# A change to a kernel

A Trainium2 kernel in raw Bass for eight cores. Each change is traced through the code before it is run; then its result is given, and at the end why.

## The inputs

From the reference program:

~~~python
D_MODEL = 1024
BATCH = 4
SEQ = 8192
DEPTH = 1
CHUNK = 64
MIX_WIDTH = D_MODEL
CONV_WIDTH = MIX_WIDTH // 2
CONV_GROUPS = 8
CONV_K = 3
GMLP_WIDTH = MIX_WIDTH - CONV_WIDTH
GMLP_HEADS = 8
GMLP_HEAD_DIM = GMLP_WIDTH // GMLP_HEADS
GMLP_BLOCK = 128
D_FF = 4 * D_MODEL
IN_PROJ = 3 * CONV_WIDTH + 2 * GMLP_WIDTH
EPS = 1e-6
kernel_name = "hybrid_conv_gmlp_parallel_block"
def setup_inputs(seed: int = 0) -> dict:
    key = jax.random.key(seed)
    ks = jax.random.split(key, 16)
    f32 = jnp.float32
    nrm = lambda k, shape, scale: (jax.random.normal(k, shape, f32) * scale)
    return {
        "x": jax.random.normal(ks[0], (BATCH, SEQ, D_MODEL), f32),
        "norm1_g": 1.0 + nrm(ks[1], (DEPTH, D_MODEL), 0.02),
        "w_in": nrm(ks[2], (DEPTH, D_MODEL, IN_PROJ), D_MODEL ** -0.5),
        "conv_w": nrm(ks[3], (DEPTH, CONV_WIDTH, CONV_K), CONV_K ** -0.5),
        "gmlp_ln_g": 1.0 + nrm(ks[4], (DEPTH, GMLP_WIDTH), 0.02),
        "gmlp_ln_b": nrm(ks[5], (DEPTH, GMLP_WIDTH), 0.02),
        "gmlp_ws": nrm(ks[6], (DEPTH, GMLP_HEADS, GMLP_BLOCK, GMLP_BLOCK), GMLP_BLOCK ** -0.5),
        "gmlp_bs": 1.0 + nrm(ks[7], (DEPTH, GMLP_HEADS, GMLP_BLOCK), 0.02),
        "out_norm_conv_g": 1.0 + nrm(ks[8], (DEPTH, CONV_WIDTH), 0.02),
        "out_norm_gmlp_g": 1.0 + nrm(ks[9], (DEPTH, GMLP_WIDTH), 0.02),
        "w_out": nrm(ks[10], (DEPTH, MIX_WIDTH, D_MODEL), MIX_WIDTH ** -0.5),
        "norm2_g": 1.0 + nrm(ks[11], (DEPTH, D_MODEL), 0.02),
        "w_up": nrm(ks[12], (DEPTH, D_MODEL, D_FF), D_MODEL ** -0.5),
        "w_down": nrm(ks[13], (DEPTH, D_FF, D_MODEL), D_FF ** -0.5),
        "final_g": 1.0 + nrm(ks[14], (D_MODEL,), 0.02),
    }
~~~

## The kernel

This version passes the check below. Parts that the changes do not touch are left out, as marked.

~~~python
import contextlib
import itertools
import numpy as np
import concourse.bass as bass
import concourse.mybir as mybir
from concourse.bass_utils import run_bass_kernel_spmd
F32 = mybir.dt.float32
BF16 = mybir.dt.bfloat16
ALU = mybir.AluOpType
AF = mybir.ActivationFunctionType
NCORES = 8
D = 1024
# ... lines 13 to 15 left out
MT = 512
# ... lines 17 to 28 left out
    def wait_ge(self, sem, value):
        if value > self.had.get(id(sem), 0):
            self.e.wait_ge(sem, value)
            self.had[id(sem)] = value
def step(work, n=1):
    for _ in itertools.islice(work, n):
        pass
def sum_counts():
    order = [("ya", 0), ("yb", 0), ("n2", 0), ("n2", 1), ("n1", 2), ("fn", 0)]
    for g in range(1, NGRP):
        a, b = 2 * g, 2 * g + 1
        order += [("n1", b), ("ya", a), ("yb", a), ("ya", b), ("yb", b), ("n2", a), ("n2", b), ("fn", a - 1)]
        if g < NGRP - 1:
            order.append(("n1", a + 2))
# ... lines 43 to 49 left out
def root_counts():
    order = []
    for g in range(NGRP):
        a, b = 2 * g, 2 * g + 1
        order += [("ya", a), ("yb", a), ("ya", b), ("yb", b)]
# ... lines 55 to 59 left out
def build_program():
# ... lines 61 to 84 left out
    with es:
# ... lines 86 to 89 left out
        X = [sb(f"X{i}", [128, 8, MT], F32) for i in range(3)]
# ... lines 91 to 100 left out
        YA = sb("YA", [128, 4, MT], F32)
# ... lines 102 to 114 left out
        LNS = sb("LNS", [128, 3, 4], F32)
        LNM = sb("LNM", [128, 4, 2], F32)
# ... lines 117 to 152 left out
        s_lns = sem("v_sums")
        s_lnm = sem("v_variance")
        s_lnr = sem("v_rstd")
        s_lnb = sem("v_bias")
# ... lines 157 to 165 left out
        s_yn = [sem(f"yn_done{h}") for h in range(2)]
# ... lines 167 to 171 left out
        s_dv = sem("dve_own")
# ... lines 173 to 175 left out
        def ybuf(m, which):
            if m < 2 and which == "b":
                return X[2][:, 4 * m:4 * m + 4, :]
            return YA if (m == 0 or (m > 1 and which == "a")) else YB
# ... lines 180 to 193 left out
        def yn_value(m, which, c):
            return 8 * (m // 2) + (4 if which == "b" else 0) + c + 1
        def at_value(m, p, fc):
            return 32 * (m // 2) + 8 * p + fc + 1
        def root_unused(q, i):
            for (k, m), j in ROOTS.items():
                if j == i - 2 and k == "fn":
                    q.wait_ge(s_fn, 8 * m + 8)
                elif j == i - 2 and k[0] == "y":
                    q.wait_ge(s_yn[m % 2], yn_value(m, k[1], 3))
# ... lines 204 to 207 left out
        def _(e):
# ... lines 209 to 242 left out
            def stat(key, m):
                i, _sq, ad, n = SUMS[key, m]
                ps, done = take((key, m), SB)
                q.wait_ge(s_ad, ad + n - 1)
                ones = ONESE if n == 4 else ONESD
                e.matmul(ps[:, :], lhsT=ones[:, :], rhs=SSUM[i % 2][:, :], start=True, stop=True).then_inc(done, 1)
            def stat_le(m):
                if m < 2:
                    q.wait_ge(s_ss, m + 1)
                    src = SSUM[m]
                else:
                    src = SSUM[SUMS["n1", m][0] % 2]
                ps, done = take(("le", m), SB)
                for t in range(4):
                    ins = e.matmul(ps[:, HW * t:HW * (t + 1)], lhsT=src[:, 128 * t:128 * (t + 1)],
                                   rhs=ONESD[:, 0:HW], start=True, stop=True)
                ins.then_inc(done, 1)
# ... lines 260 to 269 left out
            def v_tile(m, ts, between=None):
                g, hm = m // 2, m % 2
                for t in ts:
                    if between:
                        between(t)
                    ps, done = take(("v", m, t))
                    for k in range(8):
                        wait_ht(m, False, k)
                        if t == 0 and k == 0 and g > 0:
                            q.wait_ge(s_wvp, 16 * g)
                        ins = e.matmul(ps[:, :], lhsT=HT[:, hm, k, t * 128:(t + 1) * 128], rhs=RING[0][:, k, 512:1024],
                                       start=k == 0, stop=k == 7)
                    ins.then_inc(done, 1)
            def conv_part(m, c, which):
                g, hm = m // 2, m % 2
                slot, off, qq = {"C": (1, 512, 2 + c // 2), "X": (0, 0, c // 2), "B": (1, 0, c // 2)}[which]
                ps, done = take((which, m, c))
# ... lines 287 to 302 left out
            def conv_pair(m, cs):
                for which in "XC":
                    for c in cs:
                        conv_part(m, c, which)
# ... lines 307 to 310 left out
            def su(m, c):
                g, hm = m // 2, m % 2
                vh = vhat(m)
                ps, done = take(("S", m, c))
                q.wait_ge(s_vh, 4 * m + 4)
                q.wait_ge(s_wsr, 1)
                for t in range(4):
                    for hh in range(2):
                        h = 2 * c + hh
                        ins = e.matmul(ps[64 * hh:64 * hh + 64, t * 128:(t + 1) * 128], lhsT=vh[:, t, h * 64:(h + 1) * 64],
                                       rhs=WST[:, h, :], start=True, stop=True)
                ins.then_inc(done, 1)
                ps, done = take(("U", m, c))
                wait_w(2, g, (c // 2,))
                project(ps[:, :], done, lambda k: RING[2][:, k, c * 128:(c + 1) * 128], lambda k: HT[:, hm, k, :], range(8))
            def y_stat_pe(m, which):
                ps, done = take(("y" + which, m), SB)
                for c in range(4):
                    q.wait_ge(s_pq, 16 + (4 if which == "b" else 0) + c + 1)
                    ins = e.matmul(ps[:, :], lhsT=ONESE[:, :], rhs=VH[:, c, :], start=c == 0, stop=c == 3)
                ins.then_inc(done, 1)
            def out_part(m, dc, es_, ps, done):
                q.wait_ge(s_yn[m % 2], yn_value(m, "b" if es_[-1] > 3 else "a", 3))
                project(ps[:, :], done, lambda k: RING[3][:, k, dc * 128:(dc + 1) * 128],
                        lambda k: ATY[:, (m % 2) * 8 + k, :], es_)
            def out_proj(m, stats):
                wait_w(3, m // 2, ())
                four = [take(("out", m, dc)) for dc in range(4)]
                for dc in range(4):
                    out_part(m, dc, range(0, 4), *four[dc])
                for dc in range(8):
                    if dc in stats:
                        stats[dc]()
                    if dc < 4:
                        out_part(m, dc, range(4, 8), *four[dc])
                    else:
                        out_part(m, dc, range(8), *take(("out", m, dc)))
            def up(m, p, stats=()):
                hm = m % 2
                for fc in range(8):
                    if fc in stats:
                        stats[fc]()
                    ps, done = take(("up", m, p, fc))
                    wait_w(4 + 2 * p, m // 2, range(4))
                    for k in range(8):
                        wait_ht(m, True, k)
                        ins = e.matmul(ps[:, :], lhsT=RING[(4 + 2 * p) % 4][:, k, fc * 128:(fc + 1) * 128],
                                       rhs=HT[:, hm, k, :], start=k == 0, stop=k == 7)
                    ins.then_inc(done, 1)
# ... lines 360 to 379 left out
            ss = take(("n1", 0), SB)
# ... lines 381 to 395 left out
            for k in range(8):
# ... lines 397 to 402 left out
                if k == 2:
                    stat_le(0)
# ... lines 405 to 410 left out
            v_tile(1, (3,))
            ss = take(("n1", 1), SB)
            for c in range(8):
                first_stat(1, c, ss)
            conv_part(0, 0, "X")
            conv_part(0, 1, "X")
            conv_part(0, 0, "C")
            stat_le(1)
            conv_part(0, 1, "C")
# ... lines 420 to 430 left out
            ins.then_inc(bdone, 1)
            for c in range(4):
                su(0, c)
            conv_part(1, 2, "X")
            conv_part(1, 3, "X")
            stat("ya", 0)
            conv_part(1, 2, "C")
            conv_part(1, 3, "C")
            stat("yb", 0)
            conv_part(1, 2, "B")
            conv_part(1, 3, "B")
            for c in range(4):
                su(1, c)
            for g in range(NGRP):
                a, b = 2 * g, 2 * g + 1
                last = g == NGRP - 1
                if g > 0:
                    v_tile(a, range(4))
# ... lines 449 to 475 stand in the diff
                        elif p == 1 and g > 0:
                            up(b, 1, {2: lambda: stat("fn", a - 1)})
                        else:
                            up(b, p)
                        if p == 2 and not last:
                            down(a, p, stats={2: lambda: stat("n1", a + 2), 4: lambda: stat_le(a + 2)})
                        else:
                            down(a, p)
                        down(b, p)
                        continue
                    down(a, p, close=True)
                    up(b, p, {2: lambda: stat("fn", a)})
                    if not last:
                        down(b, p, close=True)
            b, slot = NMT - 1, (5 + 6) % 4
            for hf in range(2):
                lo = hf * HM
                def tail_part(dc, ks, ps, done):
# ... lines 494 to 500 left out
                if hf == 1:
                    tp, tdone = take(("ts", 0), SB)
# ... lines 503 to 508 left out
            tp, tdone = take(("ts", 1), SB)
# ... lines 510 to 514 left out
        def _(e):
            q = Queue(e)
            own = [0]
            def mark(ins):
                ins.then_inc(s_dv, 1)
                own[0] += 1
                return own[0]
# ... lines 522 to 528 left out
            def adds(key, m):
                i, sq, ad, n = SUMS[key, m]
                acc = SACC[i % 2]
                for c in range(1, n):
                    q.wait_ge(s_sq, sq + c + 1)
                    j = ad + c - 1
                    if c > 1:
                        q.wait_ge(s_ad, j)
                    if c < n - 1:
                        dst = acc
                    else:
                        dst = SSUM[i % 2]
                        before = [k for k, v in SUMS.items() if v[0] == i - 2]
                        for k in before:
                            b, u = U[("le", k[1]) if k[0] == "n1" else k]
                            q.wait_ge(full[b], u)
                        if i < 2:
                            b, u = U["le", i]
                            q.wait_ge(full[b], u)
                    e.tensor_tensor(out=dst[:, :], in0=acc[:, :], in1=SQF[j % 2][:, :], op=ALU.add).then_inc(s_ad, 1)
                    yield
            def y_root(m, which):
                ps, done = landed(("y" + which, m))
                r = RS[ROOTS["y" + which, m] % 2]
                root_unused(q, ROOTS["y" + which, m])
                e.scalar_tensor_tensor(out=r[:, :], in0=MS[m % 2][:, :], scalar=EPS, in1=ps[:, :], op0=ALU.mult,
                                       op1=ALU.add).then_inc(done, 1)
            def y_scale(m, which):
                src = ybuf(m, which)
                gb, eb = (GCONV, 0) if which == "a" else (GGM, 4)
                i = ROOTS["y" + which, m]
                for c in range(4):
                    q.wait_ge(s_rs, i + 1)
                    e.scalar_tensor_tensor(out=ATY[:, (m % 2) * 8 + eb + c, :], in0=src[:, c, :], scalar=pcol(gb, c),
                                           in1=RS[i % 2][:, :], op0=ALU.mult, op1=ALU.mult).then_inc(s_yn[m % 2], 1)
                    yield
            def final_scale(m):
                i = ROOTS["fn", m]
                for k in range(8):
                    q.wait_ge(s_rs, i + 1)
                    e.scalar_tensor_tensor(out=X[m % 3][:, k, :], in0=X[m % 3][:, k, :], scalar=pcol(GF, k),
                                           in1=RS[i % 2][:, :], op0=ALU.mult, op1=ALU.mult).then_inc(s_fn, 1)
                    yield
            def ln_eps(m):
                ps, done = landed(("le", m))
                v = ps[:, 0:4 * HW].rearrange("p (t j) -> p t j", t=4)
                if m > 1:
# ... lines 576 to 596 stand in the diff
            def v_bias(m, u):
                ts = slice(2 * u, 2 * u + 2)
                q.wait_ge(s_lnr, 2 * m + u + 1)
                e.scalar_tensor_tensor(out=LNB[:, ts], in0=LNM[:, ts, 0], scalar=-1.0, in1=LNR[:, ts], op0=ALU.mult,
                                       op1=ALU.mult).then_inc(s_lnb, 1)
            def v_bn(m, t):
                ps, done = landed(("v", m, t))
                if m > 0:
                    q.wait_ge(s_dv, own[0])
                w = mark(e.bn_stats(out=BNS[:, t, :], in_=ps[:, :]))
                return w
            def v_bn2(m, t, w):
                q.wait_ge(s_dv, w)
                if m > 0:
                    q.wait_ge(s_lnb, t // 2 + 1)
                mark(e.bn_aggr(out=LNM[:, t, :], in_=BNS[:, t, :]))
            zs = [0]
            z_read = []
# ... lines 615 to 623 left out
            def conv_c(m, c):
                i = take_rl()
                rl_read[i] = ("X", m, c)
                ps, done = landed(("C", m, c))
                q.wait_ge(s_r2, m + 1)
                e.tensor_tensor(out=RL[i][:, :], in0=ps[:, :], in1=R2[m % 2][:, :], op=ALU.mult).then_inc(done, 1)
                return i
            def conv_x(m, c, i):
                z = zs[0]
                zs[0] += 1
                zb = Z[z % 2]
                if z > 1:
                    q.wait_ge(s_tap, z - 1)
                    q.wait_ge(s_dv, z_read[z - 2])
                ps, done = landed(("X", m, c))
                read_before(("C", m, c))
                e.tensor_tensor(out=zb[:, 2:2 + MT], in0=ps[:, :], in1=RL[i][:, :], op=ALU.mult).then_inc(done, 1)
                return z
            def conv_join(m, c, z):
                zb = Z[z % 2]
                q.wait_ge(s_dv, tail_of[c])
                w = mark(e.tensor_copy(out=zb[:, 0:2], in_=ZT[:, c, :]))
                q.wait_ge(s_dv, w)
                read_before(("X", m, c))
                tail_of[c] = mark(e.tensor_copy(out=ZT[:, c, :], in_=zb[:, MT:MT + 2]))
                return w
            def conv_taps(m, c, z, joined):
                zb, y = Z[z % 2], ybuf(m, "a")
                w = joined
                q.wait_ge(s_tap, z + 1)
                for tap in (1, 0):
                    q.wait_ge(s_dv, w)
                    w = mark(e.scalar_tensor_tensor(out=y[:, c, :], in0=zb[:, tap:tap + MT], scalar=pcol(CW, 3 * c + tap),
                                                    in1=y[:, c, :], op0=ALU.mult, op1=ALU.add))
                z_read.append(w)
                return w
            def conv_b(m, c, w):
                y = ybuf(m, "a")
# ... lines 662 to 675 stand in the diff
                if m == 0:
                    hc = cs[0] // 2
                    ps, done = landed(("hz", hc))
                    v = ps[:, 0:4 * HW].rearrange("p (c j) -> p c j", c=2)
                    q.wait_ge(s_ch, hc + 1)
                    e.tensor_tensor(out=ZH[:, 2 * hc:2 * hc + 2, :], in0=v[:, :, HW:2 * HW], in1=CH[:, 2 * hc:2 * hc + 2, :],
                                    op=ALU.mult).then_inc(done, 1)
                    read_before(("hz", hc))
                    w = mark(e.tensor_copy(out=ZT[:, 2 * hc:2 * hc + 2, :], in_=ZH[:, 2 * hc:2 * hc + 2, HW - 2:HW]))
                    for c in cs:
                        tail_of[c] = w
                ww = [conv_join(m, c, z) for c, z in zip(cs, zz)]
                step(work, n)
                ww = [conv_taps(m, c, z, w) for c, z, w in zip(cs, zz, ww)]
                for c, w in zip(cs, ww):
                    conv_b(m, c, w)
            def su(m, c, work=(), n=0):
                i = take_rl()
                rl_read[i] = ("U", m, c)
                y = ybuf(m, "b")
                ps, done = landed(("S", m, c))
                bias = BIAS[:, c, :].unsqueeze(1).broadcast_to([128, 4, 128])
                e.scalar_tensor_tensor(out=RL[i][:, :].rearrange("p (t i) -> p t i", t=4),
                                       in0=ps[:, :].rearrange("p (t i) -> p t i", t=4), scalar=pcol(GLN, c), in1=bias,
                                       op0=ALU.mult, op1=ALU.add).then_inc(done, 1)
                step(work, n and 1)
                ps, done = landed(("U", m, c))
                read_before(("S", m, c))
                e.tensor_tensor(out=y[:, c, :], in0=ps[:, :], in1=RL[i][:, :], op=ALU.mult).then_inc(done, 1)
                step(work, n - 1 if n else 0)
            added = {}
            def add_x(key, m, dc):
                ps, done = landed(key)
                if (m, dc) in added:
                    read_before(added[m, dc])
                added[m, dc] = key
                e.tensor_tensor(out=X[m % 3][:, dc, :], in0=ps[:, :], in1=X[m % 3][:, dc, :], op=ALU.add).then_inc(done, 1)
            def out_proj(m, work, n):
                for dc in range(8):
                    add_x(("out", m, dc), m, dc)
                    step(work, n)
            ups = [0]
            def up(m, p, work=(), skip=0):
                hm = m % 2
                for fc in range(8):
                    r = ups[0]
                    ups[0] += 1
                    if r >= 4:
                        was = relu_order[r - 4]
                        q.wait_ge(s_at[was[0] % 2], at_value(*was))
                    relu_order.append((m, p, fc))
                    if r % 4 in rl_read:
                        read_before(rl_read.pop(r % 4))
                    ps, done = landed(("up", m, p, fc))
                    q.wait_ge(s_rsf, m + 1)
                    e.scalar_tensor_tensor(out=RL[r % 4][:, :], in0=ps[:, :], scalar=0.0, in1=RSF[hm][:, :], op0=ALU.max,
                                           op1=ALU.mult).then_inc(done, 1)
                    if fc >= skip:
                        step(work)
            relu_order = []
            def down(m, p, work=(), skip=0):
                for dc in range(8):
                    add_x(("dn", m, p, dc), m, dc)
# ... lines 739 to 745 left out
            def cast_wv(k):
                q.wait_ge(s_wvl[k // 2], 16)
                e.tensor_copy(out=RING[0][:, k, 512:1024], in_=X[2][:, k, :]).then_inc(s_wv, 1)
            def gain(m, k):
                q.wait_ge(s_x[m][k // 2], 16)
                e.tensor_scalar(out=HT[:, m, k, :], in0=X[m][:, k, :], scalar1=pcol(G1, k), scalar2=None,
                                op0=ALU.mult).then_inc(s_htd, 1)
# ... lines 753 to 765 left out
            w1 = v_bn(0, 1)
            v_bn2(0, 0, w0)
            gain(1, 5)
            v_bn2(0, 1, w1)
# ... lines 770 to 782 left out
            def halo(k):
                q.wait_ge(s_hr, 1)
                e.scalar_tensor_tensor(out=HH[:, k, :], in0=XH[:, k, :], scalar=pcol(G1, k), in1=RSH, op0=ALU.mult,
                                       op1=ALU.mult).then_inc(s_hh, 1)
            w1 = v_bn(1, 1)
# ... lines 788 to 791 left out
            v_bn2(1, 1, w1)
# ... lines 793 to 805 left out
            ya0 = adds("ya", 0)
            conv_pair(1, (0, 1), ya0, 1)
            q.wait_ge(s_wst[0], 16)
            w = mark(e.tensor_copy(out=WST[:, 0:4, :], in_=WSF[0]))
            q.wait_ge(s_wst[1], 16)
            w = mark(e.tensor_copy(out=WST[:, 4:8, :], in_=WSF[1]))
            q.wait_ge(s_dv, w)
# ... lines 813 to 815 left out
            for c in range(4):
                ps, done = landed(("bias",))
                ins = e.scalar_tensor_tensor(out=BIAS[:, c, :], in0=ps[:, 128 * c:128 * (c + 1)], scalar=pcol(BLN, c),
                                             in1=BIAS[:, c, :], op0=ALU.mult, op1=ALU.add)
                if c < 3:
                    w = mark(ins)
                else:
                    ins.then_inc(done, 1)
            q.wait_ge(s_dv, w)
            read_before(("bias",))
            su(0, 0)
            su(0, 1)
            su(0, 2, ya0, 1)
            su(0, 3)
            step(ya0, 2)
            yb0 = adds("yb", 0)
            step(yb0, 2)
            y_root(0, "a")
            step(yb0, 1)
            early = itertools.chain(y_scale(0, "a"))
            ii = [conv_c(1, c) for c in (2, 3)]
            zz = [conv_x(1, c, i) for c, i in zip((2, 3), ii)]
            ww = [conv_join(1, c, z) for c, z in zip((2, 3), zz)]
            step(early, 1)
            ww0 = conv_taps(1, 2, zz[0], ww[0])
            step(early, 1)
            ww1 = conv_taps(1, 3, zz[1], ww[1])
            conv_b(1, 2, ww0)
            conv_b(1, 3, ww1)
            step(early, 2)
            y_root(0, "b")
            early = itertools.chain(y_scale(0, "b"))
            for c in range(4):
                su(1, c, early, 1)
            step(early, 4)
            for g in range(NGRP):
# ... lines 852 to 895 stand in the diff
                work = y_scale(b, "a")
                add_x(("out", a, 4), a, 4)
                step(work, 2)
                add_x(("out", a, 5), a, 5)
                step(work, 2)
                y_root(b, "b")
                add_x(("out", a, 6), a, 6)
                add_x(("out", a, 7), a, 7)
                step(y_scale(b, "b"), 4)
                work = adds("n2", a)
                out_proj(b, work, 1)
                work = adds("n2", b)
                up(a, 0, work, 1)
                up(b, 0)
                down(a, 0)
                down(b, 0)
                work = adds("fn", a - 1) if g > 0 else iter(())
                up(a, 1, work, 1)
                up(b, 1)
# ... lines 915 to 917 left out
                work = adds("n1", a + 2) if not last else iter(())
                up(a, 2)
                up(b, 2, work, 1)
# ... lines 921 to 924 left out
                up(a, 3)
                work = adds("fn", a)
                down(a, 3, work, 2)
                up(b, 3, work)
# ... lines 929 to 934 left out
            for hf in range(2):
                lo, hi = hf * HM, (hf + 1) * HM
                for dc in range(8):
                    ps, done = landed(("tl", hf, dc))
                    read_before(added[b, dc])
                    e.tensor_tensor(out=X[b % 3][:, dc, lo:hi], in0=ps[:, 0:HM], in1=X[b % 3][:, dc, lo:hi],
                                    op=ALU.add).then_inc(done, 1)
                for k in range(8) if hf == 1 else ():
                    q.wait_ge(s_rs, ROOTS["t", 0] + 1)
                    read_before(("tl", 0, k))
                    e.scalar_tensor_tensor(out=X[b % 3][:, k, 0:HM], in0=X[b % 3][:, k, 0:HM], scalar=pcol(GF, k),
                                           in1=RS[ROOTS["t", 0] % 2][:, 0:HM], op0=ALU.mult, op1=ALU.mult).then_inc(s_tf, 1)
            for k in range(8):
                q.wait_ge(s_rs, ROOTS["t", 1] + 1)
                read_before(("tl", 1, k))
                e.scalar_tensor_tensor(out=X[b % 3][:, k, HM:MT], in0=X[b % 3][:, k, HM:MT], scalar=pcol(GF, k),
                                       in1=RS[ROOTS["t", 1] % 2][:, 0:HM], op0=ALU.mult, op1=ALU.mult).then_inc(s_tf, 1)
        @block.scalar
        def _(e):
            q = Queue(e)
            own = [0]
            def mark(ins):
                ins.then_inc(s_ac, 1)
                own[0] += 1
                return own[0]
# ... lines 960 to 982 left out
            def y_squares(m, which):
                return squares("y" + which, m, ybuf(m, which),
                               lambda c: read_before(("B" if which == "a" else "U", m, c)))
            def x_landed(m):
                return lambda c: q.wait_ge(s_x[m % 3][c // 2], x_value(m))
            def n1_root(m):
                hm = m % 2
                ps, done = landed(("n1", m))
                w = mark(e.activation(out=R2[hm][:, :], in_=ps[:, :], func=AF.Ln, bias=EPST[:, :], scale=1.0))
                if m < 2:
                    e.activation(out=SSUM[m][:, :], in_=ps[:, :], func=AF.Identity).then_inc(s_ss, 1)
                e.activation(out=MS[hm][:, :], in_=ps[:, :], func=AF.Identity, bias=EPST[:, :], scale=1.0).then_inc(done, 1)
                q.wait_ge(s_ac, w)
                e.activation(out=R2[hm][:, :], in_=R2[hm][:, :], func=AF.Exp, scale=-1.0).then_inc(s_r2, 1)
            def y_root(m, which):
                r = RS[ROOTS["y" + which, m] % 2]
                read_before(("y" + which, m))
                w = mark(e.activation(out=r[:, :], in_=r[:, :], func=AF.Ln))
                q.wait_ge(s_ac, w)
                e.activation(out=r[:, :], in_=r[:, :], func=AF.Exp, scale=-0.5).then_inc(s_rs, 1)
# ... lines 1003 to 1010 left out
            def n2_root(m):
                r = RSF[m % 2]
                ps, done = landed(("n2", m))
                e.activation(out=r[:, :], in_=ps[:, :], func=AF.Ln, bias=EPST[:, :], scale=1.0).then_inc(done, 1)
                read_before(("n2", m))
                e.activation(out=r[:, :], in_=r[:, :], func=AF.Exp, scale=-0.5).then_inc(s_rsf, 1)
            def gain(m, base, k):
                e.activation(out=HT[:, m % 2, k, :], in_=X[m % 3][:, k, :], func=AF.Identity,
                             scale=pcol(base, k)).then_inc(s_hta[m % 2], 1)
            def gains1(m):
                for k in range(8):
                    q.wait_ge(s_x[m % 3][k // 2], x_value(m))
                    landed(("up", m - 2, 3, 7))
# ... lines 1024 to 1031 left out
            def v_root(m, u):
                ts = slice(2 * u, 2 * u + 2)
                q.wait_ge(s_lnm, 2 * m + u + 1)
                w = mark(e.activation(out=LNR[:, ts], in_=LNM[:, ts, 1], func=AF.Ln))
                q.wait_ge(s_ac, w)
                e.activation(out=LNR[:, ts], in_=LNR[:, ts], func=AF.Exp, scale=-0.5).then_inc(s_lnr, 1)
            def v_norm(m, t):
                ps, done = landed(("v", m, t))
                q.wait_ge(s_lnb, 2 * m + t // 2 + 1)
                vn[0] += 1
                w = 4 * m + t + 1
                ins = e.activation(out=vhat(m)[:, t, :], in_=ps[:, :], func=AF.Identity, bias=LNB[:, t:t + 1],
                                   scale=LNR[:, t:t + 1])
                ins.then_inc(done, 1)
            vn = [0]
            def v_done():
                e.activation(out=LNS[:, 2, 0:1], in_=EPST[:, :], func=AF.Identity).then_inc(s_vh, 4)
            def v_sums(m, t):
                ps, done = landed(("v", m, t))
                vh = vhat(m)
                if t == 0:
                    q.wait_ge(s_lnm, 2 * m)
                w = e.activation(out=vh[:, t, :], in_=ps[:, :], func=AF.Identity, accum_out=LNS[:, 0, t:t + 1])
                w.then_inc(s_lns, 1)
                q.wait_ge(s_lns, 8 * (m - 2) + 2 * t + 1)
                w = e.activation(out=vh[:, t, :], in_=ps[:, :], func=AF.Square, accum_out=LNS[:, 1, t:t + 1])
                w.then_inc(s_lns, 1)
            def tap(m, c):
                read_before(("X", m, c))
                e.activation(out=ybuf(m, "a")[:, c, :], in_=Z[zs[0] % 2][:, 2:2 + MT], func=AF.Identity,
                             scale=pcol(CW, 3 * c + 2)).then_inc(s_tap, 1)
                zs[0] += 1
            zs = [0]
            ups = [0]
            def relu2(m, p, work=(), n=0, roots=None):
                hm = m % 2
                for fc in range(8):
                    if roots and fc in roots:
                        roots[fc]()
                    r = ups[0]
                    ups[0] += 1
                    read_before(("up", m, p, fc))
                    if p > 0:
                        landed(("dn", m, p - 1, 7))
                    else:
                        landed(("out", m, 7))
                    e.activation(out=ATY[:, hm * 8 + fc, :], in_=RL[r % 4][:, :], func=AF.Square).then_inc(s_at[hm], 1)
                    step(work, n)
            for j in range(4):
                e.dma_start(out=X[2][:, 2 * j:2 * j + 2, :], in_=wv[:, 2 * j:2 * j + 2, :]).then_inc(s_wvl[j], 16)
# ... lines 1082 to 1084 left out
            def sq_pe(m, c):
                if m == 1:
                    if c < 7:
                        q.wait_ge(s_sp, c + 1)
                    else:
                        landed(("n1", 0))
                e.activation(out=ATY[:, 2 + c, :], in_=X[m][:, c, :], func=AF.Square).then_inc(s_pq, 1)
# ... lines 1092 to 1101 left out
            n1_root(0)
# ... lines 1103 to 1117 left out
            n1_root(1)
# ... lines 1119 to 1127 left out
            tap(0, 0)
            halo_c(0)
            tap(0, 1)
            ya0 = y_squares(0, "a")
            step(ya0, 2)
            tap(1, 0)
            tap(1, 1)
            tap(0, 2)
            halo_c(1)
            tap(0, 3)
            step(ya0, 2)
            def y_sq_pe(which, c):
                read_before(("B" if which == "a" else "U", 1, c))
                if which == "a":
                    landed(("S", 0, 3))
                else:
                    landed(("ya", 1))
                e.activation(out=VH[:, c, :], in_=ybuf(1, which)[:, c, :], func=AF.Square).then_inc(s_pq, 1)
            yb0 = y_squares(0, "b")
            step(yb0, 4)
            y_root(0, "a")
            y_sq_pe("a", 0)
            y_sq_pe("a", 1)
            tap(1, 2)
            tap(1, 3)
            y_root(0, "b")
            y_sq_pe("a", 2)
            y_sq_pe("a", 3)
            for g in range(NGRP):
                a, b = 2 * g, 2 * g + 1
                last = g == NGRP - 1
                if g > 0:
                    for t in range(4):
                        v_sums(a, t)
                    v_root(a, 0)
                    v_norm(a, 0)
                    v_norm(a, 1)
                    v_root(a, 1)
                    v_norm(a, 2)
                    v_norm(a, 3)
                    v_done()
                    w1 = gains1(b)
                    w2 = squares("n1", b, X[b % 3], x_landed(b))
                    for c in range(4):
                        tap(a, c)
# ... lines 1173 to 1183 stand in the diff
                    v_norm(b, 0)
                    v_norm(b, 1)
                    v_root(b, 1)
                    v_norm(b, 2)
# ... lines 1188 to 1196 stand in the diff
                    step(w1, 1)
                    y_root(b, "a")
                    step(w1, 3)
                    y_root(b, "b")
                else:
                    w1 = gains2(a)
                    step(w1, 1)
                    y_root(b, "a")
                    for c in range(4):
                        y_sq_pe("b", c)
                    step(w1, 3)
                    y_root(b, "b")
                w2 = squares("n2", a, X[a % 3], lambda c: read_before(("out", a, c)))
                step(w2, 2)
# ... lines 1211 to 1219 stand in the diff
                relu2(b, 0)
                w2 = iter(())
                if g > 0:
                    w2 = squares("fn", a - 1, X[(a - 1) % 3], lambda c: read_before(("dn", a - 1, 3, c)))
                relu2(a, 1, w2, 2)
                relu2(b, 1, roots={4: lambda: fn_root(a - 1)} if g > 0 else None)
                relu2(a, 2)
                w2 = iter(())
                if not last:
                    w2 = squares("n1", a + 2, X[(a + 2) % 3], x_landed(a + 2))
                relu2(b, 2, w2, 2)
                if not last:
                    n1_root(a + 2)
                relu2(a, 3)
                if not last:
                    step(gains1(a + 2), 8)
                w2 = squares("fn", a, X[a % 3], lambda c: read_before(("dn", a, 3, c)))
                step(w2, 8)
                relu2(b, 3, roots={4: lambda: fn_root(a)})
            b = NMT - 1
            for hf in range(2):
                lo, hi = hf * HM, (hf + 1) * HM
                for dc in range(8):
                    read_before(("tl", hf, dc))
                    if hf == 1:
                        if dc < 7:
                            q.wait_ge(s_sp, 7 + 7 + dc + 1)
                        else:
                            landed(("ts", 0))
                    e.activation(out=VS[:, dc, :], in_=X[b % 3][:, dc, lo:hi], func=AF.Square).then_inc(s_ts, 1)
                i = ROOTS["t", hf]
                root_unused(q, i)
                ps, done = landed(("ts", hf))
                e.activation(out=RS[i % 2][:, 0:HM], in_=ps[:, 0:HM], func=AF.Ln, bias=EPST[:, :], scale=1.0).then_inc(done, 1)
                read_before(("ts", hf))
                e.activation(out=RS[i % 2][:, 0:HM], in_=RS[i % 2][:, 0:HM], func=AF.Exp, scale=-0.5).then_inc(s_rs, 1)
        @block.gpsimd
        def _(e):
# ... lines 1258 to 1261 left out
            def slot_free(i, g):
# ... lines 1263 to 1265 left out
                if i < 3:
                    consumed(("up" if i % 2 == 0 else "dn", b - 2, 2 + i // 2, 7))
                elif i == 3:
                    consumed(("dn", b - 2, 3, 7))
                elif i == 4:
                    consumed(("X", b, 3))
# ... lines 1272 to 1277 left out
                else:
                    consumed(("up" if i % 2 == 0 else "dn", b, (i - 8) // 2, 7))
# ... lines 1280 to 1294 left out
            for g in range(NGRP):
# ... lines 1296 to 1299 left out
                else:
# ... lines 1301 to 1303 left out
                    q.wait_ge(s_yn[1], yn_value(b, "b", 3))
# ... lines 1305 to 1310 left out
                consumed(("up", a, 0, 7))
                whole(6, g)
                consumed(("up", b, 0, 7))
# ... lines 1314 to 1322 left out
        def _(e):
            q = Queue(e)
            def load_x(m):
                xb = m % 3
                for j in range(4):
# ... lines 1328 to 1330 left out
                    e.dma_start(out=X[xb][:, 2 * j:2 * j + 2, :], in_=src).then_inc(s_x[xb][j], 16)
            def store_x(m):
                dst = oT[m].rearrange("p (k t) -> p k t", k=8)
                for j in range(4):
                    q.wait_ge(s_fn, 8 * m + 2 * j + 2)
                    e.dma_start(out=dst[:, 2 * j:2 * j + 2, :], in_=X[m % 3][:, 2 * j:2 * j + 2, :]).then_inc(s_st[m % 3][j], 16)
            src = xT[0].rearrange("p (k t) -> p k t", k=8)
            for j in range(4):
                e.dma_start(out=X[0][:, 2 * j:2 * j + 2, :], in_=src[:, 2 * j:2 * j + 2, :]).then_inc(s_x[0][j], 16)
# ... lines 1340 to 1347 left out
            for g in range(NGRP):
# ... lines 1349 to 1352 left out
                if not last:
                    if g == 0:
                        q.wait_ge(s_yn[1], yn_value(1, "b", 3))
                    bk, n = U["up", a, 1, 0]
# ... lines 1357 to 1363 left out
            for hf in range(2):
                for j in range(4):
                    q.wait_ge(s_tf, 8 * hf + 2 * j + 2)
                    e.dma_start(out=dst[:, 2 * j:2 * j + 2, hf * HM:(hf + 1) * HM],
                                in_=X[b % 3][:, 2 * j:2 * j + 2, hf * HM:(hf + 1) * HM]).then_inc(s_tst[hf], 16)
# ... lines 1369 to 1429 left out
~~~

## The check

Each version is built for the chip and then run in the instruction-level simulator with its race detector on. The run must end, and the outputs must be finite and agree with the reference within bounds. A version can fail by a data race, a semaphore race, a deadlock, NaN or inf, wrong values, a read of memory that it has not written, or a refusal by the build. The simulator fills memory that was never written with NaN and refuses most reads of bytes that still belong to an earlier tile.

## Change 1, to the kernel above

~~~diff
--- before.py
+++ after.py
@@ -449,27 +449,24 @@
                     for c in range(4):
                         for which in "CXB":
                             conv_part(a, c, which)
-                    su(a, 0)
-                    su(a, 1)
-                    stat("n1", b)
-                    su(a, 2)
-                    stat_le(b)
-                    su(a, 3)
-                    v_tile(b, range(4), lambda t: stat("ya", a) if t == 1 else None)
+                    for c in range(4):
+                        su(a, c)
+                    v_tile(b, range(4), lambda t: stat("n1", b) if t == 0 else stat_le(b) if t == 2 else None)
+                    stat("ya", a)
                     for c in range(4):
                         for which in "CXB":
                             conv_part(b, c, which)
-                            if c == 0 and which == "X":
-                                stat("yb", a)
+                        if c == 0:
+                            stat("yb", a)
                     for c in range(4):
                         su(b, c)
                 if g == 0:
                     out_proj(a, {1: lambda: y_stat_pe(b, "a"), 5: lambda: y_stat_pe(b, "b")})
                 else:
                     out_proj(a, {1: lambda: stat("ya", b), 5: lambda: stat("yb", b)})
-                out_proj(b, {7: lambda: stat("n2", a)})
+                out_proj(b, {})
                 for p in range(4):
-                    up(a, p)
+                    up(a, p, {1: lambda: stat("n2", a)} if p == 0 else {})
                     if p < 3:
                         if p == 0:
                             up(b, 0, {2: lambda: stat("n2", b)})
@@ -576,21 +573,20 @@
                     q.wait_ge(s_lnm, 2 * (m - 2) + 2)
                 e.tensor_scalar(out=LNE[:, m % 2, :], in0=v[:, :, 0], scalar1=8.0 * EPS if m < 2 else EPS,
                                 scalar2=EPS * EPS, op0=ALU.mult, op1=ALU.add).then_inc(done, 1)
+            def v_variance_sums(m, u):
+                ts = slice(2 * u, 2 * u + 2)
+                q.wait_ge(s_lns, 8 * (m - 2) + 4 * u + 4)
+                q.wait_ge(s_lnb, 2 * m - 2 + u + 1)
+                w = mark(e.tensor_scalar(out=LNM[:, ts, 0], in0=LNS[:, 0, ts], scalar1=1.0 / 512.0, scalar2=None,
+                                         op0=ALU.mult))
+                q.wait_ge(s_dv, w)
+                w = mark(e.tensor_tensor(out=LNS[:, 2, ts], in0=LNM[:, ts, 0], in1=LNM[:, ts, 0], op=ALU.mult))
+                q.wait_ge(s_dv, w)
+                mark(e.scalar_tensor_tensor(out=LNM[:, ts, 1], in0=LNS[:, 1, ts], scalar=1.0 / 512.0,
+                                            in1=LNS[:, 2, ts], op0=ALU.mult, op1=ALU.subtract))
             def v_variance(m, u):
                 ts = slice(2 * u, 2 * u + 2)
-                if m < 2:
-                    q.wait_ge(s_dv, own[0])
-                else:
-                    q.wait_ge(s_lns, 8 * (m - 2) + 4 * u + 4)
-                    q.wait_ge(s_lnb, 2 * m - 2 + u + 1)
-                    w = mark(e.tensor_scalar(out=LNM[:, ts, 0], in0=LNS[:, 0, ts], scalar1=1.0 / 512.0, scalar2=None,
-                                             op0=ALU.mult))
-                    q.wait_ge(s_dv, w)
-                    w = mark(e.tensor_tensor(out=LNS[:, 2, ts], in0=LNM[:, ts, 0], in1=LNM[:, ts, 0], op=ALU.mult))
-                    q.wait_ge(s_dv, w)
-                    w = mark(e.scalar_tensor_tensor(out=LNM[:, ts, 1], in0=LNS[:, 1, ts], scalar=1.0 / 512.0,
-                                                    in1=LNS[:, 2, ts], op0=ALU.mult, op1=ALU.subtract))
-                    q.wait_ge(s_dv, w)
+                q.wait_ge(s_dv, own[0])
                 read_before(("le", m))
                 e.tensor_tensor(out=LNM[:, ts, 1], in0=LNM[:, ts, 1], in1=LNE[:, m % 2, ts],
                                 op=ALU.add).then_inc(s_lnm, 1)
@@ -662,14 +658,17 @@
                 ps, done = landed(("B", m, c))
                 q.wait_ge(s_dv, w)
                 e.tensor_tensor(out=y[:, c, :], in0=ps[:, :], in1=y[:, c, :], op=ALU.mult).then_inc(done, 1)
-            def conv(m, c, work=(), n=0):
-                i = conv_c(m, c)
-                step(work, n and 1)
-                z = conv_x(m, c, i)
-                w = conv_join(m, c, z)
-                step(work, n - 1 if n else 0)
-                w = conv_taps(m, c, z, w)
-                conv_b(m, c, w)
+            def conv(m, behind):
+                z = w = 0
+                for c in range(4):
+                    i = conv_c(m, c)
+                    z1 = conv_x(m, c, i)
+                    w1 = conv_join(m, c, z1)
+                    if c > 0:
+                        conv_b(m, c - 1, conv_taps(m, c - 1, z, w))
+                    z, w = z1, w1
+                    behind(c)
+                conv_b(m, 3, conv_taps(m, 3, z, w))
             def conv_pair(m, cs, work=(), n=0):
                 ii = [conv_c(m, c) for c in cs]
                 zz = [conv_x(m, c, i) for c, i in zip(cs, ii)]
@@ -852,44 +851,47 @@
                 a, b = 2 * g, 2 * g + 1
                 last = g == NGRP - 1
                 if g > 0:
+                    v_variance_sums(a, 0)
                     v_variance(a, 0)
                     v_bias(a, 0)
+                    v_variance_sums(a, 1)
                     v_variance(a, 1)
                     v_bias(a, 1)
-                    work = adds("n1", b)
-                    conv(a, 0)
-                    for c in range(1, 4):
-                        conv(a, c, work, 2)
-                    step(work, 8)
-                    work = adds("ya", a)
+                    n1b = adds("n1", b)
+                    conv(a, lambda c: step(n1b, 1 if c > 0 else 0))
                     for c in range(4):
-                        su(a, c, work, 1)
-                    step(work, 3)
+                        su(a, c, n1b, 1)
+                    step(n1b, 8)
+                    step(adds("ya", a), 3)
+                    step(adds("yb", a), 3)
+                    v_variance_sums(b, 0)
                     ln_eps(b)
-                    step(adds("yb", a), 3)
-                    y_root(a, "a")
                     v_variance(b, 0)
-                    work = itertools.chain(y_scale(a, "a"))
                     v_bias(b, 0)
-                    step(work, 2)
+                    v_variance_sums(b, 1)
                     v_variance(b, 1)
-                    step(work, 2)
                     v_bias(b, 1)
-                    conv(b, 0)
-                    y_root(a, "b")
-                    work = itertools.chain(y_scale(a, "b"))
-                    for c in range(1, 4):
-                        conv(b, c, work, 2)
-                    step(work, 4)
-                    work = adds("ya", b)
+                    scale_a, scale_b = y_scale(a, "a"), y_scale(a, "b")
+                    def behind(c):
+                        if c == 0:
+                            y_root(a, "a")
+                        if c == 1:
+                            step(scale_a, 2)
+                            y_root(a, "b")
+                        if c == 2:
+                            step(scale_a, 2)
+                        if c == 3:
+                            step(scale_b, 2)
+                    conv(b, behind)
+                    step(scale_b, 2)
                     for c in range(4):
-                        su(b, c, work, 1)
-                    step(work, 3)
+                        su(b, c)
+                    step(adds("ya", b), 3)
                 work = adds("yb", b) if g > 0 else iter(())
                 add_x(("out", a, 0), a, 0)
+                step(work, 1)
+                add_x(("out", a, 1), a, 1)
                 step(work, 2)
-                add_x(("out", a, 1), a, 1)
-                step(work, 1)
                 add_x(("out", a, 2), a, 2)
                 y_root(b, "a")
                 add_x(("out", a, 3), a, 3)
@@ -1173,11 +1175,10 @@
                         step(w1, 2)
                         step(w2, 2)
                     step(y_squares(a, "a"), 4)
-                    n1_root(b)
                     step(y_squares(a, "b"), 4)
                     v_sums(b, 0)
+                    n1_root(b)
                     v_sums(b, 1)
-                    y_root(a, "a")
                     v_root(b, 0)
                     v_sums(b, 2)
                     v_sums(b, 3)
@@ -1188,9 +1189,11 @@
                     v_norm(b, 3)
                     v_done()
                     tap(b, 0)
+                    y_root(a, "a")
+                    tap(b, 1)
                     y_root(a, "b")
-                    for c in range(1, 4):
-                        tap(b, c)
+                    tap(b, 2)
+                    tap(b, 3)
                     step(y_squares(b, "a"), 4)
                     step(y_squares(b, "b"), 4)
                     w1 = gains2(a)
@@ -1211,9 +1214,9 @@
                 step(w1, 4)
                 step(w2, 6)
                 w1 = gains2(b)
-                step(w1, 6)
+                step(w1, 7)
                 n2_root(a)
-                step(w1, 2)
+                step(w1, 1)
                 w2 = squares("n2", b, X[b % 3], lambda c: read_before(("out", b, c)))
                 relu2(a, 0, w2, 2)
                 n2_root(b)
~~~

### Trace

1. Hunks in order.
 - PE, g>0: `su(a, 0..3)` runs as one loop. `stat("n1", b)` and `stat_le(b)` move into `v_tile(b)` at t = 0 and t = 2. `ya` of a follows `v_tile(b)`, and `yb` of a follows the whole c = 0 triple of conv b. `n2` of a moves from `out_proj(b)` to `up(a, 0)` at fc = 1. This touches the SB bank and SSUM.
 - DVE: `v_variance` is split and `v_variance_sums` is new (LNS, LNM, `s_dv`).
 - DVE: `conv(m, behind)` is skewed by one chunk (Z, ZT, RL, `ybuf(m, "a")`, `z_read`).
 - DVE group body: sums, roots and scales are reordered. `y_scale(a, "a")` moves from before conv b into its callbacks. One step of the `yb` adds moves.
 - ACT: `n1_root(b)` goes after `v_sums(b, 0)`. `y_root(a, "a")` goes after `tap(b, 0)`, and `y_root(a, "b")` after `tap(b, 1)`.
 - ACT: `gains2(b)` is split 7 + 1 around `n2_root(a)`.

2. PE stats against the DVE sums. The order of `adds` calls stays n1 b, ya a, yb a, ya b, yb b, n2 a, n2 b, which is the order of `sum_counts`. Could the final `yb` add of a deadlock? Its i-2 predecessor is n1 b, so it waits for `full` of `le` b. PE issues that at t = 2 of `v_tile(b)`, after v(b,0) and v(b,1). If SB is one bank, `le` needs n1's consumer, `n1_root(b)`. ACT runs that after `v_sums(b, 0)`, and v(b,0) is issued before t = 2. `stat("n1", b)` needs the n1 sums, which DVE finishes by `step(n1b, 8)`, before `yb`. No cycle appears; the body of `take` is left out.

3. The n1 sums inside conv a. `behind` steps one add at c = 1, 2 and 3. Add 1 needs squares 0 and 1, which ACT issues after `tap(a, 0)`. DVE has passed `conv_taps(a, 0)` by then, so that tap is done. Add 3 needs square 3, issued after `tap(a, 1)`. With two SQF buffers, squares 4 and 5 need adds 2 and 3. Those come at c = 2 and c = 3, behind taps that ACT has already issued. The four `su` calls give adds 4 to 7, and the generator has 7. The counts close.

4. Variance split. `v_variance_sums(b, 0)` waits `s_lns` for 8*(b-2)+4, reached by `v_sums(b, 0)` and `v_sums(b, 1)`. ACT meets those before `v_root(b, 0)`. `ln_eps(b)` then releases `le`. `v_variance` waits `q.wait_ge(s_dv, own[0])`, which covers the last `mark` of the sums. The operand shapes are those of the removed branch. Nothing fails here.

5. Skewed conv and Z. At c = 2, `conv_x` reads `z_read[z - 2]`, the entry for c = 0, appended by `conv_taps` during the c = 1 trip. At c = 0 and 1 the entries come from the previous conv. `q.wait_ge(s_tap, z - 1)` protects the tap's read of the same Z buffer. Each `conv_join` result is paired with its own z. Z is safe.

6. Skewed conv and the y buffer: who still needs the old contents of `ybuf(b, "a")`? The code returns `YA if (m == 0 or (m > 1 and which == "a")) else YB`. For g = 1, a = 2 and b = 3, so `ybuf(2, "a")` and `ybuf(3, "a")` are both YA. `y_scale(a, "a")` reads `src[:, c, :]` of YA, while `tap(b, c)` writes `ybuf(m, "a")[:, c, :]`, the same bytes.

7. Old protection. All four `y_scale(a, "a")` steps were issued before `conv(b, 0)`. `tap(b, c)` waits `read_before(("X", m, c))`, so its X product came from an instruction behind all four reads on the DVE queue, which the Trainium skill describes as strict FIFO (TensorE page).

8. New order on DVE for conv b:
 - c = 0: C0, X0, join 0, root ya.
 - c = 1: C1, X1, join 1, taps 0, B0, then `step(scale_a, 2)`, reading YA chunks 0 and 1, then root yb.
 - c = 2: C2, X2, join 2, taps 1, B1, then `step(scale_a, 2)`, reading chunks 2 and 3.
 
 On ACT: tap 0, root ya, tap 1, root yb, tap 2, tap 3.

9. Chunk 0. `tap(3, 0)` waits only for X(3,0) and overwrites `YA[:, 0, :]`. ACT's `y_root(2, "a")` follows it, and `y_scale(2, "a")` waits `s_rs` from that root. So the read is ordered after the write and takes tile 3's chunk 0, already multiplied by B0. That is wrong data on every schedule, though ordered.

10. Chunk 1. `tap(3, 1)` waits for X(3,1), which DVE issues before `step(scale_a, 2)`. The DVE read of `YA[:, 1, :]` in that step waits `s_rs`, incremented by an ACT instruction before `tap(3, 1)`. Could another wait order the pair? `conv_taps(3, 0)` waits `s_tap` for tap 0 only. `conv_b(3, 0)` waits for B and `s_dv`. The `s_tap` wait for tap 1 is in `conv_taps(3, 1)`, after the read. In the other direction, tap 1 waits for nothing incremented by `y_scale`; the `s_yn` increments are not in `tap`. Neither access is ordered against the other: an ACT write and a DVE read of the same SBUF bytes.

11. Chunks 2 and 3. Before tap 2, ACT runs `y_root(2, "b")`, which waits for DVE's root yb; that follows scale steps 0 and 1 only. Tap 2 waits for X2, issued before scale steps 2 and 3. So `YA[:, 2, :]` has the same unordered pair. Tap 3 waits for X3, issued after scale step 3, so chunk 3 is ordered. The later `y_scale(a, "b")` reads YB, and `su(b)` writes YB only after `step(scale_b, 2)`, behind its `read_before(("S", m, c))`.

12. Remaining hunks. `n2_root(a)` after seven gains of b needs `n2` from `up(a, 0)` at fc = 1. That follows the `out_proj(b)` matmuls, and the seven gains wait on out b chunks that DVE produces without n2. The moved `yb` step gives three adds still. RS parity: root yb of a takes the next root index after ya of a, and `root_unused` for ya of b waits on `s_yn` of a. No stall is found there.

13. Ranking. No deadlock was found before conv b of g = 1. The first faults come there. Chunk 0 is overwritten in an ordered way, giving finite wrong values that would show only at the final comparison. Chunks 1 and 2 have an ACT write against a DVE read of YA that no semaphore orders, and the race detector meets this during the run. The forecast is a data race on YA between `tap(b, 1)` and `y_scale(a, "a")`.

Verdict before the run: it fails with a data race (chance of passing: 3 in 100).

### Result

The version failed with a data race.

~~~text
RaceCondition: Single-core race (core 0)
READ(YA) without proper synchronization with prior op WRITE(YA) which is DVE instruction #430, but this READ is only synchronized with DVE instructions through #429.
Prior Instruction I-8821 : DVE TensorTensor out=[dt.float32@YA_set:[[2048, 128], [1, 512]]] in=[dt.float32@PS5_set:[[512, 128], [1, 512]], dt.float32@YA_set:[[2048, 128], [1, 512]]] op=AluOpType.mult  update:S[ps_free5]++1
Current Instruction I-8823 : DVE TensorScalarPtr out=[dt.bfloat16@ATY_set:[[8192, 128], [1, 512]]] in=[dt.float32@YA_set:[[2048, 128], [1, 512]], dt.float32@PRM_set+24:[[52, 128], [1, 1]], dt.float32@RS1_set:[[512, 128], [1, 512]]] op0=AluOpType.mult reverse0=False op1=AluOpType.mult reverse1=False apply_transpose=False is_tensor_scalar_addr=False is_scalar_tensor_tensor=True is_tensor_tensor_scan=False negate_second_output=False  update:S[yn_done0]++1
~~~

## Trying a fix

Step 9 found it. The prior write, DVE #430 from PS5, is `conv_b(3, 0)` on YA chunk 0; the current read is `y_scale(2, "a")`, chunk 0, its own clock synchronized through #429. Ordering this pair would keep wrong data: each chunk's read must precede its tap, as steps 10 and 11 show.

~~~diff
--- before.py
+++ after.py
@@ -873,12 +873,11 @@
                     v_bias(b, 1)
                     scale_a, scale_b = y_scale(a, "a"), y_scale(a, "b")
+                    y_root(a, "a")
+                    step(scale_a, 1)
                     def behind(c):
-                        if c == 0:
-                            y_root(a, "a")
+                        if c < 3:
+                            step(scale_a, 1)
                         if c == 1:
-                            step(scale_a, 2)
                             y_root(a, "b")
-                        if c == 2:
-                            step(scale_a, 2)
                         if c == 3:
                             step(scale_b, 2)
@@ -1189,6 +1188,6 @@
                     v_norm(b, 3)
                     v_done()
+                    y_root(a, "a")
                     tap(b, 0)
-                    y_root(a, "a")
                     tap(b, 1)
                     y_root(a, "b")
~~~

Scale chunk 0 now precedes X(b,0), and `behind(c)` reads chunk c + 1 before X(b,c+1), so each tap's existing wait covers the old read. ACT's root `ya` no longer waits behind `tap(b, 0)`, which avoids a cycle. The four `scale_a` steps still end before `scale_b` starts. The remaining risk is a later fault in the left-out bank or RS bookkeeping, or in the moved n2 statistics of later groups. Chance of passing: 82 in 100.

The patched version passed the check.

The run confirms that the patched version passes with each `scale_a` read ahead of its chunk's X; it was not run on a chip. This cures the fault and keeps most of the interleaving. It gives up placing ACT's `y_root(a, "a")` behind `tap(b, 0)` and DVE's root and first scale behind X(b,0).

"Step 9 found it" goes too far: step 9 found the overwrite but called the accesses ordered, and it did not name the `conv_b` pair.

## Why change 1 failed

Two rules decide the case. The first is the Trainium skill's VectorE page: the DRAIN after every DVE op does not make a same-engine read-after-write safe, so a wait or an explicit drain is needed. `q.wait_ge(s_rs, i + 1)` is met by ACT without waiting for `conv_b(b, 0)`, and the `s_dv` wait inside `conv_b` covers only the taps before it. The second is that the read must find its own tile's contents, which a wait after `conv_b` would not give.

Before the change both held. All four `y_scale(a, "a")` steps stood ahead of `conv(b, 0)` on DVE, so each `tap(b, c)`, through its wait for X(b,c), came after the read of the same chunk. ACT's `y_root(a, "a")` stood ahead of `tap(b, 0)`, so the reads could be issued that early.

A chip is harmed: even a wait after `conv_b` would deliver tile b's data scaled as tile a's.

The trace in hindsight. The forecast was right, through steps 6 to 8: shared `YA`, and `y_scale(a, "a")` placed behind conv b. The pair that it named was not the reported one.

Step 9 is right that chunk 0 is wrong data on every schedule, but false in "though ordered" and in "already multiplied by B0", which no wait makes certain. The `s_rs` wait orders the read after `tap(b, 0)`, but not after `conv_b(b, 0)`, the last writer of chunk 0. Step 13 repeats the slip: "overwritten in an ordered way, giving finite wrong values that would show only at the final comparison".

Steps 10 and 11 (`tap` against `y_scale`, chunks 1 and 2) are consistent with the code, but no run reported those pairs. The patched version has neither fault, as each chunk is read before the X product that its tap waits for. Steps 2 and 3 lean on the bodies of `take` and the squares, left out.

To carry over. When a read of a buffer shared by successive tiles is moved behind the next tile's work, list every writer of those bytes on each engine, the reader's own included. The read must be ordered after the last writer of its own tile and before the first writer of the next tile; a wait on the next tile's writer only makes the wrong contents certain.
